# A change to a kernel

A Trainium2 kernel in raw Bass. Each change is traced through the code before it is run; then its result is given, and at the end why.

## The inputs

From the reference program:

~~~python
D_MODEL = 1024
BATCH = 1
SEQ = 256
DEPTH = 1
CHUNK = 64
Q_BLOCK = 128
HEAD_DIM = 64
D_MIX = D_MODEL
SB_HEADS = 8
SB_WIDTH = SB_HEADS * HEAD_DIM
RW_WIDTH = D_MIX - SB_WIDTH
RW_HEADS = RW_WIDTH // HEAD_DIM
DECAY_LORA = 64
AAA_LORA = 64
GATE_LORA = 128
RW_PROJ = 3 * RW_WIDTH + DECAY_LORA + AAA_LORA + GATE_LORA
PROJ_WIDTH = 3 * SB_WIDTH + RW_PROJ
D_FF = 2816
FFN_HALF = 0.5
RMS_EPS = 1e-6
LNX_EPS = 64e-5
GRID_W = 64
CTX_LEN = 256
EPS = 1e-6
N_HEADS = 8
HEAD_DIM_2 = D_MODEL // 16
QK_W = N_HEADS * 2 * HEAD_DIM_2
V_W = N_HEADS * 2 * HEAD_DIM_2
ATTN_SCALE = HEAD_DIM_2 ** -0.5
ROT_FREQS = HEAD_DIM_2 // 4
ROPE_BASE = 10000.0
LAMBDA_STD = 0.1
F_GROUPS = 4
F_GROUP_DIM = D_MODEL // 8
F_W = F_GROUPS * F_GROUP_DIM
Q_OFF = 0
K_OFF = Q_OFF + QK_W
V_OFF = K_OFF + QK_W
F_OFF = V_OFF + V_W
GA_OFF = F_OFF + F_W
GF_OFF = GA_OFF + D_MODEL
PROJ_W = GF_OFF + D_MODEL
N_GROUPS = 4
EXPERTS_PER_GROUP = 4
N_EXPERTS = N_GROUPS * EXPERTS_PER_GROUP
def setup_inputs(seed=0):
    out = dict(first_inputs(seed))
    for name, value in second_inputs(seed + 1).items():
        if name != "x":
            out[name + "_2"] = value
    return out
def setup_inputs(seed=0):
    import zlib
    import numpy as np
    out = dict(_drawn_inputs(seed))
    spreads = {}
    factors = {'sb_q_norm': 3.624,
     'sb_k_norm': 3.914,
     'rw_w2': 5.597,
     'rw_a0': 3.681,
     'rw_k_k': 4.615,
     'rw_k_a': 3.308,
     'rw_ln_w': 3.91,
     'rw_ln_b': 8.0,
     'norm_ffn2': 3.319,
     'b_mod_2': 3.524,
     'norm1_g_2': 8.0,
     'norm2_g_2': 6.545,
     'lam_q1_2': 64.0,
     'lam_k1_2': 64.0,
     'lam_q2_2': 5.192,
     'lam_k2_2': 4.702,
     'subln_g_2': 8.0,
     'b_router_group_2': 8.0,
     'b_router_expert_2': 8.0,
     'final_g_2': 8.106}
    for name, (base, spread) in spreads.items():
        noise = np.random.default_rng([zlib.crc32(name.encode()), seed]).standard_normal(out[name].shape)
        drawn = base * np.exp(spread * noise) if base else spread * noise
        out[name] = __import__('jax').numpy.asarray(drawn.astype(out[name].dtype))
    for name, factor in factors.items():
        out[name] = (out[name] * factor).astype(out[name].dtype)
    return out
~~~

## The kernel

This version passes the check below. Parts that the changes do not touch are left out, as marked.

~~~python
from contextlib import ExitStack
import numpy as np
import concourse.bass as bass
from concourse import mybir
P = 128
F32 = mybir.dt.float32
F32R = mybir.dt.float32r
U32 = mybir.dt.uint32
ACT = mybir.ActivationFunctionType
ALU = mybir.AluOpType
AX_X = mybir.AxisListType.X
T = 256
TT = T // P
D = 1024
KT = D // P
# ... lines 16 to 18 left out
CH = 64
NCH = T // CH
E = 16
# ... lines 22 to 28 left out
RING = 6
# ... lines 30 to 76 left out
    put("iota", np.tile(np.arange(64), (P, 1)))
# ... lines 78 to 116 left out
def build(nc, a, out):
    ctx = ExitStack()
    with ctx:
# ... lines 120 to 150 left out
        for group, events in shared.items():
# ... lines 152 to 155 left out
        def S(name):
            group = base.get(name, (name, 0))[0]
            if group not in sems:
                sems[group] = ctx.enter_context(nc.semaphore(group))
            return sems[group]
        def W(name, n):
            before = base.get(name, (name, 0))[1]
            return S(name), n + before if before else n
        def sb(name, shape):
            return ctx.enter_context(nc.sbuf_tensor(name, shape, F32))
# ... lines 166 to 173 left out
        hall, hall_r = with_r("hall", [P, 2, KT, T])
# ... lines 175 to 177 left out
        small = sb("small", [P, 72])
        c_pad = sb("c_pad", [P, KT, 32])
        ps = ctx.enter_context(nc.psum_tensor("ps", [P, 8, 512], F32))
        def C(name):
            at, n = CONSTS[name]
            return cst[:, at:at + n]
# ... lines 184 to 186 left out
        def A(blk, n=1024, off=0):
            return arena[:, blk * 1024 + off:blk * 1024 + off + n]
        def AR(blk, n=1024, off=0):
            return arena_r[:, blk * 1024 + off:blk * 1024 + off + n]
        def tiles(blk, k=4, n=T, off=0):
            return A(blk, k * n, off).rearrange("p (k n) -> p k n", k=k)
        ident, ones, head_mean = C("ident"), C("ones"), C("head_mean")
        def slot(n):
            return ring[:, (n % RING) * SLOT:(n % RING + 1) * SLOT]
        def cols(n):
            return slot(n).rearrange("p (k n) -> p k n", k=KT)
# ... lines 198 to 212 stand in the diff
            return AR(blocks[n % HI_RING], SLOT)
        def lo(n):
            return ring_r[:, (n % RING) * SLOT:(n % RING + 1) * SLOT]
        def n_split(n):
            return n if n < N_WIN else n - (N_FFN2 - N_WIN)
        def win_hi(j):
            block = (23, 21, 17, 25, None, 23, 25, None, 25, None, 7, 25, 5)[j]
            whole = gb_r[:, :, :].rearrange("p g n -> p (g n)") if block is None else AR(block, SLOT)
# ... lines 221 to 229 left out
        def at(static, it, per):
            return static if it is None else it * per + static
# ... lines 232 to 247 left out
        N_EXP = N_O2 + 4
# ... lines 249 to 266 left out
        xn = A(25, 2048).rearrange("p (t n) -> p t n", t=TT)
# ... lines 268 to 304 left out
        q_all = hall[:, 1]
# ... lines 306 to 314 left out
        heads_sq, heads_rms = hall[:, 0], hall[:, 1]
        dft_mid = A(2, 2048).rearrange("p (t g n) -> p t g n", t=TT, g=4)
        four_hi, four_lo = (AR(j).rearrange("p (k n) -> p k n", k=4) for j in (13, 14))
        heads_hi, heads_lo, y_mix_hi, y_mix_lo = (AR(j, 2048).rearrange("p (k n) -> p k n", k=8)
                                                  for j in (23, 25, 2, 4))
        y_mix = A(4, 2048).rearrange("p (k n) -> p k n", k=8)
        gated = A(6, 2048).rearrange("p (t n) -> p t n", t=TT)
        SLOTS = 64
        w_route, row_f = A(9, 160).rearrange("p (k n) -> p k n", k=KT), A(9, 1044, 160)[0:1, :]
        h_sel = A(0).rearrange("p (k n) -> p k n", k=KT)
# ... lines 325 to 333 stand in the diff
        zero_blk = A(7, 128)
        EPS_COL, LNX_COL = C("eps")[:, 0:1], C("eps")[:, 1:2]
        def banks(b0):
            return ps[:, b0:b0 + 2, :].rearrange("p b (f n) -> p (b f) n", f=2)
        block = ctx.enter_context(nc.Block())
        w_four = a["w_four_out_2"].rearrange("(k p) n -> p k n", p=P)
        w_gu = [a[k].rearrange("e (c p k) n -> e c p k n", c=2, p=P) for k in ("w_exp_gate_2", "w_exp_up_2")]
        w_dn = a["w_exp_down_2"].rearrange("e (c p k) n -> e c p k n", c=2, p=P)
# ... lines 342 to 346 left out
        def _(sp):
            def load(n, src, it=None, per=0):
                if n >= RING:
                    sp.wait_ge(*W("w_used", at(n - RING + 1, it, per)))
                view = slot(n).rearrange("p (k n) -> p k n", k=src.shape[1])
                sp.dma_start(view, src).then_inc(S(f"w_in_slot{n % RING}"), 16)
            def c256(name, c):
                return w_cols[name][:, :, bass.ds(c * 256, 256)]
# ... lines 355 to 370 left out
            for t in range(TT):
                sp.dma_start(x[:, t, :], a["x"][t * P:(t + 1) * P, :]).then_inc(S(f"x_in{t}"), 16)
# ... lines 373 to 382 left out
            for j, c in enumerate(W2_ORDER):
                load(N_WIN2 + j, c256("w_in_2", c))
            for c in range(2):
                load(N_FO + c, w_four[:, :, c * 512:(c + 1) * 512])
            for c in range(4):
# ... lines 388 to 420 stand in the diff
            sp.wait_ge(*W("stored", 16 * 2))
        @block.gpsimd
        def _(pool):
            pool.memset(c_pad[:, :, :], 0.0).then_inc(S("c_zero"), 1)
            pool.wait_ge(*W("c_zero", 1))
# ... lines 426 to 429 left out
            pool.wait_ge(*W("w_used", N_FFN1 + 3 * FFC))
# ... lines 431 to 434 left out
            for j in range(5, 10):
                pool.wait_ge(*W("win_hi", j + 1))
                pool.tensor_tensor(lo_cols(N_WIN + j), cols(N_WIN + j), win_hi(j), ALU.subtract).then_inc(
# ... lines 438 to 440 left out
            for m in (inv_t, inv_tt):
                pool.tensor_copy(m, C("eye_st").unsqueeze(1).broadcast_to([P, 16, CH])).then_inc(S("inv_init"), 1)
            pool.wait_ge(*W("sb_expo", 4))
            for level in range(6):
                for t in range(TT):
                    if level >= 2:
                        pool.wait_ge(*W("inv_x", 2 * (level - 2) + t + 1))
                        pool.wait_ge(*W("tt_added", 2 * (level - 2) + t + 1))
                    s8 = slice(8 * t, 8 * t + 8)
                    pool.tensor_tensor(level_a[level % 2][:, s8, :], ab_t[:, s8, :],
                                       C("levels")[:, level * CH:(level + 1) * CH].unsqueeze(1).broadcast_to(
                                           [P, 8, CH]), ALU.mult).then_inc(S("level_a"), 1)
# ... lines 453 to 461 stand in the diff
                pe.wait_ge(*W(f"w_in_slot{n % RING}", at(16 * (n // RING + 1), it, 16 * per // RING)))
            def split_weight(n, it=None, per=0):
                pe.wait_ge(*W("w_lo", at(n_split(n) + 1, it, per)))
            def mm(out_, lhsT, rhs, start=True, stop=True, group=False):
                return pe.matmul(out_, lhsT, rhs, start=start, stop=stop, skip_group_check=group)
            def norm_transposes(tag, b0=0, src=None):
                for t in range(TT):
                    pe.wait_ge(*W(tag + "_scaled", t + 1))
                    for k in range(KT):
                        m = pe.transpose(ps[:, b0 + k // 2, (k % 2) * T + t * P:(k % 2) * T + (t + 1) * P],
                                         (xn if src is None else src)[:, t, k * P:(k + 1) * P], ident)
# ... lines 473 to 477 left out
            def mm3(out_, w, h, start=True, stop=True, group=False):
                for i, j in ((0, 0), (1, 0), (0, 1)):
                    m = pe.matmul(out_, w[i], h[j], start=start and i + j == 0, stop=stop and j == 1,
                                  skip_group_check=group)
                return m
            def ffn(n0, tag):
                def half(n, bank, it, first=False):
# ... lines 485 to 492 left out
                    m.then_inc(S("w_used"), 1)
                def down(i, it=None):
# ... lines 495 to 507 left out
                    m.then_inc(S("w_used"), 1)
# ... lines 509 to 527 left out
            def out_rows(n0, c):
# ... lines 529 to 537 left out
                m.then_inc(S("w_used"), 1)
            def mod_part(i):
# ... lines 540 to 553 left out
                m.then_inc(S("w_used"), 1)
# ... lines 555 to 568 left out
            def gate_sums(j):
                row = slice(32 * j, 32 * j + 1)
                bank = (2, 3, 0, 1)[j]
                for g in range(2):
# ... lines 573 to 575 left out
                    m = mm(ps[:, bank, g * 256:(g + 1) * 256], ones[row, :], gate_bias[row, g, :], start=False,
                           group=True)
# ... lines 578 to 675 left out
            def sb_scores(p):
# ... lines 677 to 684 left out
                for h in range(2):
                    rows_ = slice(h * HD, (h + 1) * HD)
                    m = mm(ps[:, 2 * g + h, 256:384], kn[rows_, p, P:T], q_sb[rows_, p, P:T], start=False,
                           group=True)
# ... lines 689 to 874 left out
            mm(ps[:, 1, 0:2], ones, small[:, 34:36]).then_inc(S("lam_sum"), 1)
# ... lines 876 to 923 left out
            for c in range(2):
# ... lines 925 to 931 left out
                m.then_inc(S("w_used"), 1)
            for c in range(4):
# ... lines 934 to 942 left out
                m.then_inc(S("w_used"), 1)
            for c in range(4):
# ... lines 945 to 955 left out
                m.then_inc(S("w_used"), 1)
# ... lines 957 to 959 left out
            for t in range(TT):
                for k in range(KT):
                    mm(ps[:, 0, 32 * t:32 * t + 20], hall[:, 1, k, t * P:(t + 1) * P], w_route[:, k, :],
                       start=k == 0, stop=False)
                m = mm(ps[:, 0, 32 * t:32 * t + 20], ones[0:1, :], row_f[:, 1024:1044], start=False)
            m.then_inc(S("logits"), 1)
            pe.wait_ge(*W("chosen", 1))
            before = C("causal")[:, 0:P]
            sel = rt(4).rearrange("p (t e) -> p t e", t=TT)
            mm(ps[:, 1, 0:16], before, sel[:, 0, :])
            mm(ps[:, 1, 16:32], before, sel[:, 1, :], stop=False)
            mm(ps[:, 1, 16:32], ones, sel[:, 0, :], start=False)
            mm(ps[:, 1, 32:48], ones, sel[:, 0, :], stop=False)
            mm(ps[:, 1, 32:48], ones, sel[:, 1, :], start=False).then_inc(S("places"), 1)
            pe.wait_ge(*W("zeros", 1))
            pe.wait_ge(*W("x4_done", 4))
# ... lines 976 to 1013 stand in the diff
                                       h_sel[:, 4 * c + k, e * SLOTS:(e + 1) * SLOTS], two[e][:, k, :],
# ... lines 1015 to 1040 stand in the diff
                                m = mm(ps[e * SLOTS:(e + 1) * SLOTS, 2 + h, :],
                                       hs_t[:, 2 * c + f, e * SLOTS:(e + 1) * SLOTS],
                                       two[e][:, f, h * 512:(h + 1) * 512], start=c == 0 and f == 0,
# ... lines 1044 to 1051 stand in the diff
        @block.scalar
        def _(act):
            def f(out_, in_, func, **kw):
                return act.activation(out_, in_, func, **kw)
            def fetch(func):
                f(small[:, 70:71], EPS_COL, func)
            def norm(tag):
                for t in range(TT):
# ... lines 1060 to 1063 left out
                    f(xn[:, t, :], x[:, t, :], ACT.Square, accum_out=ssum[:, t:t + 1]).then_inc(S(tag + "_ss"), 1)
                    act.wait_ge(*W(tag + "_ss", t + 1))
                    f(rstd[:, t:t + 1], ssum[:, t:t + 1], ACT.Sqrt, scale=1.0 / D, bias=EPS_COL).then_inc(
                        S(tag + "_root"), 1)
            def norm_cols(tag, gain, shift=None, b0=0, c=1):
                for k in range(4, 8):
                    act.wait_ge(*W(tag + "_turned", k // 2 + 1))
                    f(hall[:, c, k, :], ps[:, b0 + k // 2, (k % 2) * T:(k % 2 + 1) * T], ACT.Identity,
                      scale=gain(k), bias=shift(k) if shift else 0.0).then_inc(S(tag + "_cols_a"), 1)
            def norm_cols_hi(tag, gain):
                for k in range(KT):
                    act.wait_ge(*W(tag + "_turned", k // 2 + 1))
                    f(h_hi[:, k, :], ps[:, 4 + k // 2, (k % 2) * T:(k % 2 + 1) * T], ACT.Copy,
                      scale=gain(k)).then_inc(S(tag + "_hi"), 1)
            def split(n, it=None, per=0):
                act.wait_ge(*W(f"w_in_slot{n % RING}", at(16 * (n // RING + 1), it, 16 * per // RING)))
                if n_split(n) >= HI_RING and not N_FFN2 <= n < N_FFN2 + HI_RING and n != N_WIN2 + 2:
                    act.wait_ge(*W("w_used", at(n - HI_RING + 1, it, per)))
                f(hi(n), slot(n), ACT.Copy).then_inc(S("w_hi"), 1)
# ... lines 1083 to 1096 left out
            def ffn(n0, tag):
                def chunk(i, it=None):
                    act.wait_ge(*W("w_used", at(n0 + n_gate(i) + 1, it, 6)))
# ... lines 1100 to 1114 left out
            def high_in(j):
                n = N_WIN + j
                act.wait_ge(*W(f"w_in_slot{n % RING}", 16 * (n // RING + 1)))
                f(win_hi(j), cols(n), ACT.Copy).then_inc(S("win_hi"), 1)
# ... lines 1119 to 1129 left out
            def copy_out(j):
                act.wait_ge(*W("w_used", N_WIN + j + 1))
# ... lines 1132 to 1142 left out
                f(o, bank, ACT.Copy).then_inc(S("win_copied"), 1)
# ... lines 1144 to 1159 left out
            f(w_in_, cum, ACT.Exp, scale=-DECAY).then_inc(S("decays"), 1)
            f(w_inv, cum, ACT.Exp, scale=DECAY).then_inc(S("decays"), 1)
            act.wait_ge(*W("cum", 2))
            f(w_ex, sig_w, ACT.Exp, scale=-DECAY).then_inc(S("decays"), 1)
            act.wait_ge(*W("decays", 1))
            f(w_end, w_in_.rearrange("p k (c n) -> p k c n", n=CH)[:, :, :, CH - 1], ACT.Copy).then_inc(
# ... lines 1166 to 1295 left out
            def ctx_columns():
                act.wait_ge(*W("mod_cols", 3))
                act.wait_ge(*W("ctx_turned", 4))
                for k in range(4, 8):
                    f(ctx_h[:, k, :], ps[:, 4 + k // 2, (k % 2) * T:(k % 2 + 1) * T], ACT.Identity,
                      scale=mod(5, k), bias=mod(4, k)).then_inc(S("ctx_cols_a"), 1)
                act.wait_ge(*W("ctx_cols_v", 4))
                act.wait_ge(*W("ctx_cols_a", 4))
                f(both_hi[:, 0], ctx_h, ACT.Copy).then_inc(S("ctx_high"), 1)
            def ctx_keys(j):
                act.wait_ge(*W("ctx_part", j + 1))
                f(k_all[:, 2 * j:2 * j + 2, 0:T], ps[:, j, :].rearrange("p (f n) -> p f n", f=2), ACT.Copy).then_inc(
# ... lines 1308 to 1317 left out
            f(both_hi[:, 1], hall[:, 1], ACT.Copy).then_inc(S("n4_high"), 1)
# ... lines 1319 to 1321 left out
            for j in range(22):
                act.wait_ge(*W("w_used", N_WIN2 + j + 1))
# ... lines 1324 to 1327 left out
                if j < 8:
                    if j >= 2:
                        act.wait_ge(*W("roped", j - 1))
                    f(rope_raw[j % 2], halves(3 + j) if j < 3 else ps[:, 6:8, T:2 * T] if j == 3 else halves(b0),
                      ACT.Copy).then_inc(S("w2_copied"), 1)
                elif j < 12:
                    f(v_all[:, :, (j - 8) * 256:(j - 7) * 256], banks(b0), ACT.Copy).then_inc(S("w2_copied"), 1)
                else:
                    o = f_t if j < 14 else ga if j < 18 else gf
                    first = 2 * ((j - 12) % 2 if j < 14 else (j - 14) % 4)
                    f(o[:, first:first + 2, :], halves(b0), ACT.Copy).then_inc(S("w2_copied"), 1)
# ... lines 1339 to 1342 left out
            def attend(h):
                for t in range(TT):
# ... lines 1345 to 1348 left out
                    for i in range(2):
                        f(probs[n % 4][:, i, :], ps[:, 4 + 2 * t + i, :], ACT.Exp, scale=HD ** -0.5,
                          bias=small[:, 28 + 2 * t + i:29 + 2 * t + i],
                          accum_out=small[:, 36 + 2 * (n % 4) + i:37 + 2 * (n % 4) + i]).then_inc(S("att_p"), 1)
            def keep_head(h):
                act.wait_ge(*W("att_o", h + 1))
                f(heads[:, h, :], ps[:, 1, 0:T], ACT.Copy).then_inc(S("heads_kept"), 1)
# ... lines 1356 to 1359 left out
            f(small[:, 32:34], ps[:, 1, 0:2], ACT.Exp).then_inc(S("lam_exp"), 1)
            for h in range(8):
# ... lines 1362 to 1365 left out
                for t in range(TT):
# ... lines 1367 to 1369 left out
                    f(att_t[h % 2][:, :, t * P:(t + 1) * P], ps[:, 2 + t, :].rearrange("p (k n) -> p k n", k=4),
                      ACT.Copy).then_inc(S("att_t"), 1)
# ... lines 1372 to 1384 left out
            for t in range(TT):
                for g in range(2):
                    act.wait_ge(*W("dft_1", 2 * t + g + 1))
                    f(dft_mid[:, t, 2 * g:2 * g + 2, :], halves(2 * t + g), ACT.Copy).then_inc(S("dft_mid"), 1)
            for g in range(2):
# ... lines 1390 to 1392 left out
                f(four_t[:, 2 * g:2 * g + 2, :], halves(g), ACT.Copy).then_inc(S("four_t"), 1)
                act.wait_ge(*W("four_t", g + 1))
                f(four_hi[:, 2 * g:2 * g + 2, :], four_t[:, 2 * g:2 * g + 2, :], ACT.Copy).then_inc(S("four_hi"), 1)
# ... lines 1396 to 1399 left out
            for n in range(N_AO, N_O2):
                split(n)
                if n == N_AO:
                    for j in range(2):
                        s4 = slice(4 * j, 4 * j + 4)
                        act.wait_ge(*W("heads_normed", j + 1))
                        f(heads_hi[:, s4, :], heads[:, s4, :], ACT.Copy).then_inc(S("heads_hi"), 1)
            for c in range(4):
                s2 = slice(2 * c, 2 * c + 2)
                split(N_O2 + c)
                act.wait_ge(*W("y_mix", c + 1))
                f(y_mix_hi[:, s2, :], y_mix[:, s2, :], ACT.Copy).then_inc(S("y_mix_hi"), 1)
# ... lines 1412 to 1424 stand in the diff
                for k in range(4, 8):
                    f(h_sel[:, k, :], ps[:, 3, (k - 4) * P:(k - 3) * P], ACT.Identity, scale=mod(3, k),
# ... lines 1427 to 1442 stand in the diff
                f(gated[:, t, :], x[:, t, :], ACT.Square, accum_out=ssum[:, t:t + 1]).then_inc(S("n6_ss"), 1)
                act.wait_ge(*W("n6_ss", t + 1))
                f(rstd[:, t:t + 1], ssum[:, t:t + 1], ACT.Sqrt, scale=1.0 / D, bias=EPS_COL).then_inc(
                    S("n6_root"), 1)
        @block.vector
        def _(v):
# ... lines 1449 to 1453 left out
            stt, ts, tt = v.scalar_tensor_tensor, v.tensor_scalar, v.tensor_tensor
            def norm_rows(tag):
                for t in range(TT):
                    v.wait_ge(*W(tag + "_root", t + 1))
                    link(v.reciprocal(rstd[:, t:t + 1], rstd[:, t:t + 1]))
                    o, src = xn[:, t, :], x[:, t, :]
                    if tag == "n5":
                        o = o.rearrange("q (c k p) -> q c k p", c=2, k=4)
                        src = src.rearrange("q (c p k) -> q c k p", c=2, k=4)
                    ts(o, src, rstd[:, t:t + 1], None, ALU.mult).then_inc(S(tag + "_scaled"), 1)
            def split(n, it=None, per=0):
                v.wait_ge(*W("w_hi", at(n_split(n) + 1, it, per)))
                tt(lo(n), slot(n), hi(n), ALU.subtract).then_inc(S("w_lo"), 1)
            def norm_cols_lo(tag, gain):
                for k in range(KT):
                    v.wait_ge(*W(tag + "_hi", (k // 2 + 1) * 2))
                    stt(h_lo[:, k, :], ps[:, 4 + k // 2, (k % 2) * T:(k % 2 + 1) * T], gain(k), h_hi[:, k, :],
                        ALU.mult, ALU.subtract).then_inc(S(tag + "_lo"), 1)
            def norm_cols(tag, gain, shift=None, b0=0, c=1):
                for k in range(4):
                    v.wait_ge(*W(tag + "_turned", k // 2 + 1))
                    src = ps[:, b0 + k // 2, (k % 2) * T:(k % 2 + 1) * T]
# ... lines 1476 to 1481 left out
            def add_rows(tag, used, scale):
                tile_0_of = {"x1_done": 1, "x2_done": 2, "x3_done": 3}
                for t in range(TT):
                    v.wait_ge(*(W("w_used", used) if t else W("tile_0", tile_0_of[tag])))
                    for h in range(2):
                        s = slice(h * 512, (h + 1) * 512)
                        stt(x[:, t, s], ps[:, 4 + 2 * t + h, :], scale, x[:, t, s], ALU.mult, ALU.add).then_inc(
                            S(tag), 1)
            def ffn(n0, tag):
                def chunk(i, it=None):
# ... lines 1492 to 1494 left out
                    v.wait_ge(*W("w_used", at(n0 + n_up(i) + 1, it, 6)))
                    v.wait_ge(*W(tag + "_silu", at(i + 1, it, 2)))
                    if i >= 2:
                        v.wait_ge(*W("w_used", at(n0 + n_down(i - 2) + 1, it, 6)))
# ... lines 1499 to 1505 left out
                    tt(h_low, h, h_high, ALU.subtract).then_inc(S(tag + "_hidden"), 1)
# ... lines 1507 to 1523 left out
            def mod_columns():
                for q, r, j, gain in ((0, 0, 0, None), (0, 1, 4, None), (1, 0, 1, "norm1_g_2"),
# ... lines 1526 to 1528 left out
                    if q < 2:
                        turned = ps[:, 0, q * 256:(q + 1) * 256].rearrange(
                            "p (h j r) -> p j h r", h=2, j=4)[:, :, :, r]
                        two = lambda m: m.rearrange("p (j h) -> p j h", h=2)
                        m = tt(two(c_), turned, two(vec[:, at_b:at_b + 8]), ALU.add)
                    else:
                        for h in range(2):
# ... lines 1536 to 1538 left out
                            two = lambda m: m.rearrange("p (c k) -> p c k", c=2)
                            m = tt(two(c_[half_]), turned, two(vec[half_, at_b:at_b + 8]), ALU.add)
                    if gain:
                        g0 = VEC_AT[gain][0]
                        link(m)
                        stt(c_, c_, 1.0, vec[:, g0:g0 + 8], ALU.add, ALU.mult).then_inc(S("mod_cols"), 1)
            def low_in(j):
                n = N_WIN + j
                v.wait_ge(*W("win_hi", j + 1))
                tt(lo_cols(n), slot(n).rearrange("p (k n) -> p k n", k=KT), win_hi(j), ALU.subtract).then_inc(S("win_lo_v"), 1)
# ... lines 1549 to 1554 left out
            ts(small[:, 20:21], V("sb_q_norm"), 0.125, None, ALU.mult).then_inc(S("q_gain"), 1)
# ... lines 1556 to 1631 left out
            for sem, ab, rb, b0 in (("gram_b", ab_t, rb_t, 0), ("gram_k", ak_t, rk_t, 4)):
                for j in range(4):
                    v.wait_ge(*W(sem, j + 1))
                    src = ps[:, b0 + j, :].rearrange("p (i w n) -> p i w n", w=2, n=CH)
# ... lines 1636 to 1800 left out
            def four_rest(g):
                v.wait_ge(*W("four_hi", g + 1))
                tt(four_lo[:, 2 * g:2 * g + 2, :], four_t[:, 2 * g:2 * g + 2, :], four_hi[:, 2 * g:2 * g + 2, :],
                   ALU.subtract).then_inc(S("four_lo"), 1)
# ... lines 1805 to 1812 left out
            for j in range(2):
# ... lines 1814 to 1817 left out
                stt(ho, ho, small[:, 44:45], heads_rms[:, s4, :], ALU.mult, ALU.mult).then_inc(S("heads_normed"), 1)
# ... lines 1819 to 1821 left out
                tt(heads_lo[:, s4, :], ho, heads_hi[:, s4, :], ALU.subtract).then_inc(S("heads_lo"), 1)
            v.wait_ge(*W("gates_sig", 2))
            for c in range(2):
                v.wait_ge(*W("w_used", N_FO + c + 1))
# ... lines 1826 to 1829 left out
            for c in range(4):
# ... lines 1831 to 1833 left out
                v.wait_ge(*W("w_used", N_AO + c + 1))
# ... lines 1835 to 1838 left out
                tt(y_mix_lo[:, s2, :], y_mix[:, s2, :], y_mix_hi[:, s2, :], ALU.subtract).then_inc(
                    S("y_mix_lo"), 1)
            def add_gated(tag, gate, b0, used=None):
                for t in range(TT):
                    v.wait_ge(*(W("moe_sum", t + 1) if used is None else W("w_used", used) if t else
# ... lines 1844 to 1865 left out
            v.wait_ge(*W("logits", 1))
# ... lines 1867 to 1869 left out
            tt(r4(6), r4(0), b4(r1(2)), ALU.subtract).then_inc(S("route_max"), 1)
# ... lines 1871 to 1881 left out
            tt(r1(8), r1(15), r1(12), ALU.subtract).then_inc(S("route_diff"), 1)
# ... lines 1883 to 1895 left out
            link(ts(rt(21), rt(4), 1.0, 1e6, ALU.subtract, ALU.mult))
            link(tt(rt(20), rt(20), rt(21), ALU.add))
            turned = lambda m: m.rearrange("p (t e) -> p e t", t=TT)
            for r in range(4):
                tab = lambda m: m[:, 32 * r:32 * r + 32].rearrange("p (e t) -> p e t", t=TT)
                ts(tab(pos_tab), turned(rt(20)), -float(SLOTS * r), None, ALU.add).then_inc(S("tables"), 1)
                v.tensor_copy(tab(gate_tab), turned(rt(19))).then_inc(S("tables"), 1)
            ts(pos_tab[:, 128:136], C("iota")[:, 0:8], 0.0, None, ALU.mult).then_inc(S("tables"), 1)
            ts(gate_tab[:, 128:136], C("iota")[:, 0:8], 0.0, None, ALU.mult).then_inc(S("tables"), 1)
            link(v.tensor_reduce(rt(22, 1), ps[:, 1, 32:48], AX_X, ALU.max))
            for r in range(1, 4):
                m = ts(rt(23, 4)[:, r:r + 1], rt(22, 1), float(SLOTS * r), None, ALU.is_gt)
            link(m)
            link(v.tensor_reduce(rt(22, 1), rt(23, 4)[:, 1:4], AX_X, ALU.add))
            link(ts(rt(22, 1), rt(22, 1), 1.0, None, ALU.add))
            v.tensor_copy(n_rounds.bitcast(U32), rt(22, 1)).then_inc(S("rounds"), 1)
            v.wait_ge(*W("tables", 10))
            def build_pick(i):
                for t in range(TT):
                    for e in range(2):
# ... lines 1916 to 1951 stand in the diff
                v.wait_ge(*W("n6_root", t + 1))
                link(v.reciprocal(rstd[:, t:t + 1], rstd[:, t:t + 1]))
                stt(xn[:, t, :].rearrange("p (b n) -> p b n", b=2), x[:, t, :].rearrange("p (b n) -> p b n", b=2),
                    rstd[:, t:t + 1], ps[:, 0:2, :], ALU.mult, ALU.mult).then_inc(S("final"), 1)
def kernel(**inputs):
# ... lines 1957 to 1961 left out
    for name in MATRICES:
        m = np.asarray(inputs[name])
        arrays[name] = np.ascontiguousarray(m.reshape(m.shape[-2:] if m.shape[0] == 1 and m.ndim == 3 else m.shape[1:]))
    aps = {name: nc.dram_tensor("in_" + name, m.shape, F32, kind="ExternalInput").ap() for name, m in arrays.items()}
# ... lines 1966 to 1969 left out
~~~

## The check

Each version is built for the chip and then run in the instruction-level simulator with its race detector on. The run must end, and the outputs must be finite and agree with the reference within bounds. A version can fail by a data race, a semaphore race, a deadlock, NaN or inf, wrong values, a read of memory that it has not written, or a refusal by the build. The simulator fills memory that was never written with NaN and refuses most reads of bytes that still belong to an earlier tile.

## Change 1, to the kernel above

~~~diff
--- before.py
+++ after.py
@@ -198,15 +198,21 @@
         def rows(n):
             return slot(n).rearrange("p (k n) -> p k n", k=2)
         PAIR = 12
-        def exp_slot(m):
+        def exp_slot(m, u):
+            if u and m < 2:
+                return hall[:, m].rearrange("p k n -> p (k n)")
             if m < RING:
                 return slot(N_EXP + m)
             return A(11 + 2 * (m - RING), SLOT)
-        def exp_loaded(m):
+        def exp_loaded(m, u):
+            if u and m < 2:
+                return S(f"w_in_hall{m}"), 0
             if m < RING:
                 s = (N_EXP + m) % RING
                 return S(f"w_in_slot{s}"), 16 * len(range(s, N_EXP, RING))
             return S(f"w_in_more{m - RING}"), 0
+        def nth(n, pair, u, per=1):
+            return pair * (2 * per) + (u * per + n)
         def hi(n):
             blocks = (15, 13, 17) if n < N_WIN2 else (15, 0, 17) if n < N_GATES else (
                 (19, 0, 21) if n < N_FO else (11, 21, 6))
@@ -325,9 +331,11 @@
         hs, hs_t = A(1, 512), A(1, 512, 512).rearrange("p (k n) -> p k n", k=4)
         def by_twos(m, order):
             return m.rearrange(f"q (c {order}) -> q c f p", c=2, f=2)
-        y_e = A(2)
-        pick, pick_g = (A(3, 256, j).rearrange("p (t n) -> p t n", t=TT) for j in (0, 256))
-        pick_t = A(3, 256, 512).rearrange("p (t n) -> p t n", t=TT)
+        y_hi, y_lo = (AR(j).rearrange("p (h n) -> p h n", h=2) for j in (2, 5))
+        pick, pick_t = (AR(3, 256, j).rearrange("p (t n) -> p t n", t=TT) for j in (0, 512))
+        pick_s = A(3, 256, 256).rearrange("p (t n) -> p t n", t=TT)
+        gates_now, gate_s = small[:, 52:56], small[:, 50:51]
+        xn_hi, xn_lo = (AR(j, 2048).rearrange("p (t n) -> p t n", t=TT) for j in (23, 25))
         pos_tab, gate_tab = A(4, 136), A(4, 136, 136)
         n_rounds = A(4, 1, 272)
         rt = lambda j, n=32: A(8, n, 32 * j)
@@ -388,33 +396,40 @@
                 load(N_AO + c, c256("w_attn_out_2", c))
             for c in range(4):
                 load(N_O2 + c, r256("w_out_2", c))
-            def expert_pair(e0, it, first=False):
+            def expert_pair(e0, pair, u):
                 def load_expert(m, src):
-                    if first and m < RING:
+                    if pair is None and u == 0 and m < RING:
                         sp.wait_ge(*W("w_used", N_EXP + m - RING + 1))
-                    elif first:
+                    elif pair is None and u == 0:
                         if m == RING:
                             sp.wait_ge(*W("y_mix_lo", 4))
                             sp.wait_ge(*W("w_used", N_EXP))
+                    elif pair is None and m < 2:
+                        if m:
+                            sp.wait_ge(*W("logits", 1))
                     else:
-                        sp.wait_ge(*W("w_used", it * PAIR + (N_EXP + m - PAIR + 1)))
-                    sp.dma_start(exp_slot(m).rearrange("p (k n) -> p k n", k=src.shape[1]), src).then_inc(
-                        exp_loaded(m)[0], 16)
+                        ago = 2 if m < 2 else 1
+                        sp.wait_ge(*W("w_used", nth(N_EXP + m - PAIR * ago + 1, 0 if pair is None else pair, u, PAIR)))
+                    sp.dma_start(exp_slot(m, u).rearrange("p (k n) -> p k n", k=src.shape[1]), src).then_inc(
+                        exp_loaded(m, u)[0], 16)
                 for w in range(2):
                     for c in range(2):
                         for e in range(2):
                             load_expert(4 * w + 2 * c + e,
-                                        w_gu[w][bass.ds(e0 + e, 1), c, :, :, :].squeeze(0))
+                                        w_gu[w][bass.ds(e0 + (2 * u + e), 1), c, :, :, :].squeeze(0))
                 for c in range(2):
                     for e in range(2):
-                        load_expert(8 + 2 * c + e, w_dn[bass.ds(e0 + e, 1), c, :, :, :].squeeze(0))
-            expert_pair(0, 0, True)
-            with sp.Fori(1, E // 2 - 1) as pair:
-                expert_pair(pair * 2, pair)
+                        load_expert(8 + 2 * c + e, w_dn[bass.ds(e0 + (2 * u + e), 1), c, :, :, :].squeeze(0))
+            for u in range(2):
+                expert_pair(0, None, u)
+            with sp.Fori(1, E // 4 - 1) as pair:
+                for u in range(2):
+                    expert_pair(pair * 4, pair, u)
             sp.wait_ge(*W("rounds", 1))
             n_r = sp.value_load(n_rounds[0:1, 0:1].bitcast(U32), min_val=1, max_val=4)
-            with sp.Fori(E // 2 - 1, n_r * (E // 2)) as i:
-                expert_pair((i % (E // 2)) * 2, i)
+            with sp.Fori(E // 4 - 1, n_r * (E // 4)) as pair:
+                for u in range(2):
+                    expert_pair((pair % (E // 4)) * 4, pair, u)
             sp.wait_ge(*W("final", 2))
             for t in range(TT):
                 sp.dma_start(out[t * P:(t + 1) * P, :], xn[:, t, :]).then_inc(S("stored"), 16)
@@ -453,9 +468,17 @@
             pool.wait_ge(*W("inv_x", 12))
             pool.memset(A(20, 2048), 0.0).then_inc(S("u_zero"), 1)
             pool.wait_ge(*W("x4_done", 4))
-            pool.memset(y_e, 0.0).then_inc(S("y_kept_v"), 1)
-            pool.memset(pick_t, 0.0).then_inc(S("pick_t"), 1)
             pool.memset(zero_blk, 0.0).then_inc(S("zeros"), 1)
+            pool.wait_ge(*W("zeros", 1))
+            for h in range(2):
+                pool.tensor_copy(y_hi[:, h, :].rearrange("p (k n) -> p k n", k=4),
+                                 zero_blk.unsqueeze(1).broadcast_to([P, 4, P])).then_inc(S("y_zero"), 1)
+                pool.tensor_copy(y_lo[:, h, :].rearrange("p (k n) -> p k n", k=4),
+                                 zero_blk.unsqueeze(1).broadcast_to([P, 4, P])).then_inc(S("y_zero"), 1)
+            pool.tensor_copy(pick_t, zero_blk.unsqueeze(1).broadcast_to([P, TT, P])).then_inc(S("y_zero"), 1)
+            pool.wait_ge(*W("n5_turned", 4))
+            pool.wait_ge(*W("xn_hi", 1))
+            pool.tensor_tensor(xn_lo, xn, xn_hi, ALU.subtract).then_inc(S("xn_lo"), 1)
         @block.tensor
         def _(pe):
             def weight(n, it=None, per=0):
@@ -976,38 +999,36 @@
             for b in range(4):
                 m = mm(ps[:, 4 + b, :], zero_blk, cst[:, 0:512], stop=False, group=True)
             m.then_inc(S("gathered"), 1)
-            def scatter(i, sem=None):
-                pe.wait_ge(*W("y_kept_v", i + 1))
-                pe.wait_ge(*W("y_kept_a", i + 1))
-                pe.wait_ge(*W("pick_t", i + 1))
+            def scatter(sem=None):
                 for t in range(TT):
                     for h in range(2):
-                        m = mm(ps[:, 4 + 2 * t + h, :], pick_t[:, t, :], y_e[:, h * 512:(h + 1) * 512], start=False,
-                               stop=False, group=True)
+                        for y in (y_hi, y_lo):
+                            m = mm(ps[:, 4 + 2 * t + h, :], pick_t[:, t, :], y[:, h, :], start=False, stop=False,
+                                   group=True)
                     if sem:
                         m.then_inc(S(sem), 1)
-            def expert_weight(m, i):
-                sem, before = exp_loaded(m)
-                pe.wait_ge(sem, i * 16 + (before + 16))
+            def expert_weight(m, pair, u):
+                sem, before = exp_loaded(m, u)
+                pe.wait_ge(sem, pair * 16 + (before + 16) if m < 2 else nth(before + 16, pair, u, 16))
             pe.wait_ge(*W("rounds", 1))
             n_r = pe.value_load(n_rounds[0:1, 0:1].bitcast(U32), min_val=1, max_val=4)
             def gather():
                 for k in range(KT):
                     for t in range(TT):
-                        m = mm(ps[:, 2 + k // 4, (k % 4) * P:(k % 4 + 1) * P], xn[:, t, k * P:(k + 1) * P],
-                               pick[:, t, :], start=t == 0, stop=t == 1)
+                        for z in (xn_hi, xn_lo):
+                            m = mm(ps[:, 2 + k // 4, (k % 4) * P:(k % 4 + 1) * P], z[:, t, k * P:(k + 1) * P],
+                                   pick[:, t, :], start=t == 0 and z is xn_hi, stop=t == 1 and z is xn_lo)
                     if k % 4 == 3:
                         m.then_inc(S("gathered"), 1)
-            pe.wait_ge(*W("picked", 1))
-            gather()
-            with pe.Fori(0, n_r * (E // 2)) as i:
-                pe.wait_ge(*W("h_sel_v", i * 4 + 4))
-                pe.wait_ge(*W("h_sel_a", i * 4 + 4))
+            def turn(pair, u):
+                n = lambda a, per=1: nth(a, pair, u, per)
+                pe.wait_ge(*W("h_sel_v", n(4, 4)))
+                pe.wait_ge(*W("h_sel_a", n(4, 4)))
                 for w in range(2):
                     for c in range(2):
-                        two = [exp_slot(4 * w + 2 * c + e).rearrange("p (k n) -> p k n", k=4) for e in range(2)]
+                        two = [exp_slot(4 * w + 2 * c + e, u).rearrange("p (k n) -> p k n", k=4) for e in range(2)]
                         for e in range(2):
-                            expert_weight(4 * w + 2 * c + e, i)
+                            expert_weight(4 * w + 2 * c + e, pair, u)
                         for k in range(4):
                             for e in range(2):
                                 m = mm(ps[e * SLOTS:(e + 1) * SLOTS, w, :],
@@ -1015,26 +1036,31 @@
                                        start=c == 0 and k == 0, stop=c == 1 and k == 3, group=True)
                                 if k == 3:
                                     m.then_inc(S("w_used"), 1)
-                pe.wait_ge(*W("picked", i + 2))
-                pe.wait_ge(*W("y_kept_v", i + 1))
-                pe.wait_ge(*W("y_kept_a", i + 1))
+                pe.wait_ge(*W("picked", n(2)))
+                pe.wait_ge(*W("y_kept_v", n(0)))
+                pe.wait_ge(*W("y_kept_a", n(0)))
                 gather()
-                pe.wait_ge(*W("hs", i + 1))
+                pe.wait_ge(*W("hs", n(1)))
                 for k in range(4):
                     m = pe.transpose(ps[:, 0, k * P:(k + 1) * P], hs[:, k * P:(k + 1) * P], ident)
                 m.then_inc(S("hs_turned"), 1)
-                scatter(i)
-                pe.wait_ge(*W("picked_g", i + 1))
+                pe.wait_ge(*W("pick_t", n(0)))
+                scatter()
+                pe.wait_ge(*W("picked_s", n(1)))
                 for t in range(TT):
-                    m = pe.transpose(ps[:, 1, t * P:(t + 1) * P], pick_g[:, t, :], ident)
+                    pe.transpose(ps[:, 1, t * P:(t + 1) * P], pick_s[:, t, :], ident)
+                for t in range(TT):
+                    for e in range(2):
+                        m = mm(ps[e * SLOTS:(e + 1) * SLOTS, 1, T:T + 1], pick_s[:, t, e * SLOTS:(e + 1) * SLOTS],
+                               gates_now[:, 2 * e + t:2 * e + t + 1], start=t == 0, stop=t == 1, group=True)
                 m.then_inc(S("pick_turned"), 1)
-                pe.wait_ge(*W("hs_t", i + 1))
-                pe.wait_ge(*W("h_sel_v", i * 4 + 8))
-                pe.wait_ge(*W("h_sel_a", i * 4 + 8))
+                pe.wait_ge(*W("hs_t", n(1)))
+                pe.wait_ge(*W("h_sel_v", n(8, 4)))
+                pe.wait_ge(*W("h_sel_a", n(8, 4)))
                 for c in range(2):
-                    two = [exp_slot(8 + 2 * c + e).rearrange("p (k n) -> p k n", k=2) for e in range(2)]
+                    two = [exp_slot(8 + 2 * c + e, u).rearrange("p (k n) -> p k n", k=2) for e in range(2)]
                     for e in range(2):
-                        expert_weight(8 + 2 * c + e, i)
+                        expert_weight(8 + 2 * c + e, pair, u)
                     for f in range(2):
                         for h in range(2):
                             for e in range(2):
@@ -1044,8 +1070,17 @@
                                        stop=c == 1 and f == 1, group=True)
                                 if f == 1 and h == 1:
                                     m.then_inc(S("w_used"), 1)
-                pe.wait_ge(*W("pick_t", i + 2))
-            scatter(n_r * (E // 2), "moe_sum")
+            pe.wait_ge(*W("xn_lo", 1))
+            pe.wait_ge(*W("y_zero", 5))
+            pe.wait_ge(*W("picked", 1))
+            gather()
+            with pe.Fori(0, n_r * (E // 4)) as pair:
+                for u in range(2):
+                    turn(pair, u)
+            pe.wait_ge(*W("y_kept_v", n_r * (E // 2)))
+            pe.wait_ge(*W("y_kept_a", n_r * (E // 2)))
+            pe.wait_ge(*W("pick_t", n_r * (E // 2)))
+            scatter("moe_sum")
             for h in range(2):
                 m = mm(ps[:, h, :], ones[0:1, :], row_f[:, h * 512:(h + 1) * 512])
             m.then_inc(S("final_gain"), 1)
@@ -1412,13 +1447,13 @@
             fetch(ACT.Sqrt)
             norm("n5")
             norm_cols("n5", lambda k: mod(3, k), lambda k: mod(2, k), 4)
+            act.wait_ge(*W("n5_scaled", 2))
+            f(xn_hi, xn, ACT.Copy).then_inc(S("xn_hi"), 1)
             fetch(ACT.Exp)
             act.wait_ge(*W("route_max", 1))
             f(rt(7, 8), rt(6, 8), ACT.Exp).then_inc(S("route_exp"), 1)
             act.wait_ge(*W("route_diff", 1))
             f(rt(9, 2), rt(8, 2), ACT.Exp).then_inc(S("route_exp"), 1)
-            act.wait_ge(*W("y_kept_v", 1))
-            act.sem_inc(S("y_kept_a"), 1)
             act.wait_ge(*W("rounds", 1))
             n_r = act.value_load(n_rounds[0:1, 0:1].bitcast(U32), min_val=1, max_val=4)
             def select():
@@ -1427,16 +1462,21 @@
                       bias=mod(2, k)).then_inc(S("h_sel_a"), 1)
             act.wait_ge(*W("gathered", 3))
             select()
-            with act.Fori(0, n_r * (E // 2)) as i:
-                act.wait_ge(*W("w_used", i * 12 + (N_EXP + 4)))
+            def turn(pair, u):
+                n = lambda a, per=1: nth(a, pair, u, per)
+                act.wait_ge(*W("w_used", n(N_EXP + 4, 12)))
                 f(by_twos(hs, "f p"), by_twos(ps[:, 0, :], "p f"), ACT.Silu).then_inc(S("hs_silu"), 1)
-                act.wait_ge(*W("w_used", i * 12 + (N_EXP + 8)))
-                act.wait_ge(*W("gathered", i * 2 + 5))
+                act.wait_ge(*W("w_used", n(N_EXP + 8, 12)))
+                act.wait_ge(*W("gathered", n(5, 2)))
                 select()
-                act.wait_ge(*W("hs_turned", i + 1))
+                act.wait_ge(*W("hs_turned", n(1)))
                 f(hs_t, ps[:, 0, :].rearrange("p (k n) -> p k n", k=4), ACT.Copy).then_inc(S("hs_t"), 1)
-                act.wait_ge(*W("w_used", i * 12 + (N_EXP + 12)))
-                f(y_e[:, 0:512], ps[:, 2, :], ACT.Copy).then_inc(S("y_kept_a"), 1)
+                act.wait_ge(*W("gate_s", n(1)))
+                act.wait_ge(*W("w_used", n(N_EXP + 12, 12)))
+                f(y_hi, ps[:, 2:4, :], ACT.Copy, scale=gate_s).then_inc(S("y_kept_a"), 1)
+            with act.Fori(0, n_r * (E // 4)) as pair:
+                for u in range(2):
+                    turn(pair, u)
             fetch(ACT.Sqrt)
             for t in range(TT):
                 act.wait_ge(*W("x5_done", 2 * (t + 1)))
@@ -1916,36 +1956,41 @@
                         p_ = pos_tab[:, bass.ds(i * 4 + (2 * e + t), 1)]
                         m = ts(pick[:, t, e * SLOTS:(e + 1) * SLOTS], C("iota"), p_, None, ALU.is_equal)
                 m.then_inc(S("picked"), 1)
-            def build_pick_g(i):
+            def build_pick_s(i):
                 for t in range(TT):
                     for e in range(2):
                         p_ = pos_tab[:, bass.ds(i * 4 + (2 * e + t), 1)]
-                        g_ = gate_tab[:, bass.ds(i * 4 + (2 * e + t), 1)]
-                        m = ts(pick_g[:, t, e * SLOTS:(e + 1) * SLOTS], C("iota"), p_, g_, ALU.is_equal, ALU.mult)
-                m.then_inc(S("picked_g"), 1)
+                        ts(pick_s[:, t, e * SLOTS:(e + 1) * SLOTS], C("iota"), p_, None, ALU.is_equal)
+                v.tensor_copy(gates_now, gate_tab[:, bass.ds(i * 4, 4)]).then_inc(S("picked_s"), 1)
             def select():
                 for k in range(4):
                     ts(h_sel[:, k, :], ps[:, 2, k * P:(k + 1) * P], mod(3, k), mod(2, k), ALU.mult,
                        ALU.add).then_inc(S("h_sel_v"), 1)
             build_pick(0)
-            build_pick_g(0)
+            build_pick_s(0)
             v.wait_ge(*W("gathered", 3))
             select()
             build_pick(1)
             v.wait_ge(*W("rounds", 1))
             n_r = v.value_load(n_rounds[0:1, 0:1].bitcast(U32), min_val=1, max_val=4)
-            with v.Fori(0, n_r * (E // 2)) as i:
-                v.wait_ge(*W("w_used", i * 12 + (N_EXP + 8)))
-                v.wait_ge(*W("hs_silu", i + 1))
+            def turn(pair, u):
+                n = lambda a, per=1: nth(a, pair, u, per)
+                v.wait_ge(*W("w_used", n(N_EXP + 8, 12)))
+                v.wait_ge(*W("hs_silu", n(1)))
                 tt(by_twos(hs, "f p"), by_twos(hs, "f p"), by_twos(ps[:, 1, :], "p f"), ALU.mult).then_inc(S("hs"), 1)
-                v.wait_ge(*W("gathered", i * 2 + 5))
+                v.wait_ge(*W("gathered", n(5, 2)))
                 select()
-                build_pick(i + 2)
-                v.wait_ge(*W("pick_turned", i + 1))
+                build_pick(n(2))
+                v.wait_ge(*W("pick_turned", n(1)))
+                v.tensor_copy(gate_s, ps[:, 1, T:T + 1]).then_inc(S("gate_s"), 1)
                 v.tensor_copy(pick_t, ps[:, 1, 0:T].rearrange("p (t n) -> p t n", t=TT)).then_inc(S("pick_t"), 1)
-                build_pick_g(i + 1)
-                v.wait_ge(*W("w_used", i * 12 + (N_EXP + 12)))
-                v.tensor_copy(y_e[:, 512:1024], ps[:, 3, :]).then_inc(S("y_kept_v"), 1)
+                build_pick_s(n(1))
+                v.wait_ge(*W("gate_s", n(1)))
+                v.wait_ge(*W("y_kept_a", n(1)))
+                stt(y_lo, ps[:, 2:4, :], gate_s, y_hi, ALU.mult, ALU.subtract).then_inc(S("y_kept_v"), 1)
+            with v.Fori(0, n_r * (E // 4)) as pair:
+                for u in range(2):
+                    turn(pair, u)
             add_gated("x5_done", 1, 4)
             v.wait_ge(*W("final_gain", 1))
             for t in range(TT):
~~~

### Trace

1. Hunks in order.
   - `exp_slot(m, u)` and `exp_loaded(m, u)` put odd turns' weights 0 and 1 in `hall[:, m]`, on `w_in_hall{m}`. `nth` gives counts of a two-turn loop.
   - Buffers: `y_hi` is block 2, `y_lo` block 5, `pick` and `pick_t` become F32R in block 3, and `pick_s` replaces `pick_g`. `gates_now` and `gate_s` lie in `small`, `xn_hi` in blocks 23-24, and `xn_lo` over `xn` in 25-26.
   - SP: `expert_pair(e0, pair, u)`, four experts per trip.
   - Pool: zero copies on `y_zero`, then `xn_lo`.
   - PE: scatter and gather with high and low parts, a gate column at `ps[:, 1, T:T + 1]`, waits moved, the last `pick_t` wait gone.
   - ACT: `xn_hi`, then `y_hi` scaled by `gate_s`.
   - Vector: `build_pick_s`, `gate_s`, `pick_t`, `y_lo`.

2. Do the turn counts hold? `nth(n, pair, u, per)` is `pair*2*per + u*per + n`. For pair 0, u 0, `n(N_EXP + 4, 12)` is N_EXP+4. For pair 0, u 1 it is N_EXP+16, and for pair 3, u 1 it is N_EXP+88, which is turn 7: 84+4. `n(5, 2)` gives 5, 7, 19 and `n(4, 4)` gives 4, 8, 32. All match one turn index i = 2*pair+u.

3. Do the weight loads match? In turn 0, m from 0 to 11 use ring and extra slots. In turn 1, m=0 and 1 go to `hall`, and m=2 waits for `nth(N_EXP + 2 - 12 + 1, 0, 1, 12)` = N_EXP+3, which is turn 0's third use. For pair 1, u 0, m=0, `ago` is 2, so the wait is 24+N_EXP-23 = N_EXP+1, the use two turns back. PE increments `w_used` in order of m. `expert_weight` counts 16 per trip for m<2 and 32 per trip otherwise. Each semaphore gets a new DMA only after the old weight is used.

4. Is `hall` free for them? For m=1, SP waits on `logits`, whose matmuls are the last printed readers of `hall[:, 1]`. For m=0 there is no new wait, but SP has already waited for `y_mix_lo` 4 and `w_used` N_EXP. The printed use of `hall[:, 0]`, `heads_sq`, comes before `heads_normed` and so before those. Left-out lines may hold other names for it; nothing printed uses it later.

5. Can SP hang? Turn 1's m=2 waits on PE's turn 0, whose twelve weights are already issued. The fixed loop runs pairs 1 and 2, then SP waits on `rounds`, which needs no SP action from there. The last loop starts at 3 and runs to 4*n_r, matching PE's 0 to 4*n_r. Expert numbers are `(pair % 4)*4 + 2u + e`, the same as table column 4i inside each group of 32.

6. Is the first data of each new buffer written? Pool makes four copies into `y_hi` and `y_lo` and one into `pick_t`, five increments, and PE waits for `y_zero` 5. `xn_hi` waits for `n5_scaled` 2. The in-place `xn_lo` waits for both `n5_turned` 4 and `xn_hi` 1, so PE's transposes and ACT's read are done. PE waits for `xn_lo` before `gather()`. Pool touches SBUF only. The tables are 136 wide; the last `build_pick(33)` reads to column 135.

7. Is the gate column sound? PE writes `ps[e*64:(e+1)*64, 1, T:T+1]` with start at t=0 for each e. The two halves lie in different quadrants, so one half's start clears nothing of the other's. The PSUM page of the Trainium skill says that only bits are cleared, so the transposed columns 0 to 255 keep their data. `gates_now` is overwritten only in `build_pick_s(n(1))`, after `pick_turned`.

8. `y_hi` and `y_lo`: ACT waits for `gate_s` and for `w_used` N_EXP+12 of the turn, which stands after that turn's `scatter()` on PE. Vector waits for `y_kept_a` before reading banks 2 and 3, so the two engines do not meet there. The next gather into those banks waits for `y_kept_v` and `y_kept_a` n(0). `stt` has one PSUM tensor input. These close.

9. Bank 1 across turns. In turn i Vector runs `v.wait_ge(*W("pick_turned", n(1)))`, then reads `ps[:, 1, T:T + 1]` and `ps[:, 1, 0:T]`, incrementing `gate_s` and `pick_t`. Before the change PE ended each turn with `pe.wait_ge(*W("pick_t", i + 2))`; the pool memset supplied the first count, so this was Vector's copy of turn i. That line is gone. What takes its place before bank 1 is written again?

10. PE, end of turn 0: it increments `pick_turned` to 1, waits for `hs_t` 1, `h_sel_v` 8 and `h_sel_a` 8, and runs the down matmuls into banks 2 and 3. Turn 1 starts with waits for `h_sel_v` 8 and `h_sel_a` 8, already met. The w=0 matmuls write bank 0, then the w=1 matmuls write `ps[e * SLOTS:(e + 1) * SLOTS, w, :]`, all of bank 1. The waits for `y_kept_v` 1, `y_kept_a` 1 and `pick_t` 1 come only after these.

11. Could an indirect order exist? `h_sel_v` 8 comes from Vector's `select()`, before its `pick_turned` wait. `hs_t` comes from ACT after `hs_turned`, with no dependence on `gate_s`. Weights 0 to 7 come by SP, whose waits are on `w_used`, which only PE increments. `picked` 3 is waited for after the w=1 loop, and comes from `build_pick(n(2))`, also before the bank 1 reads. Nothing orders Vector's `gate_s` and `pick_t` reads of turn i before PE's bank 1 writes of turn i+1.

12. What does that mean on the chip? The PSUM page of the Trainium skill says that a TensorE write and a VectorE read in one bank and quadrant at once raise a collision, and a late read would also take up-projection sums as the pick table. Usually the down matmuls and bank 0 matmuls give Vector time, but time is no order. It repeats at every turn boundary, u 0 to u 1 and across the back edge.

13. Remaining places: the final scatter waits for `y_kept_v`, `y_kept_a` and `pick_t` at 8*n_r, so `final_gain` writes bank 1 in order there. The free columns of `small` and the `shared` list are left out and not judged.

14. Weighing: counts, loads, start-up zeros and the in-place `xn_lo` hold. The one fault found is the removed end-of-turn wait, leaving PE's w=1 writes to bank 1 unordered against Vector's `pick_t` and `gate_s` reads. Values would probably be right on a normal schedule, so the race detector should be what stops the run, at the first turn boundary. The forecast is a data race.

Verdict before the run: it fails with a data race (chance of passing: 10 in 100).

### Result

The version failed with a data race.

~~~text
PsumBankConflict: PSUM bank conflict (core 0): PE WRITE(ps) and the earlier DVE READ(ps) both use PSUM bank 1, partitions 0-31, and nothing orders them: the earlier instruction is DVE instruction #635 and engine PE is only synchronized with DVE instructions through #629.
Prior Instruction I-9493 : DVE TensorCopy out=[dt.float32r@arena_r_52_set+3584:[[27648, 128], [1, 256]]] in=[dt.float32@ps_set+512:[[4096, 128], [1, 256]]]  update:S[pick_t]++1
Current Instruction I-7077 :  PE Matmult wait:S[w_in_slot0]>=R[PE_tmp_7074] out=[dt.float32@ps_set+512:[[4096, 64], [1, 512]]] in=[dt.float32@ring_set+10240:[[12288, 128], [1, 512]], dt.float32@arena_set:[[27648, 128], [1, 64]]] start_tensor_calc=True stop_tensor_calc=False tile_size=(128, 64) tile_position=(0, 0) 
~~~

## Trying a fix

Steps 9 to 11 found it. DVE #635 is the `pick_t` copy from bank 1; PE, synchronized only through #629, issues the first w=1 matmul. The removed end-of-turn wait set it off. `pick_t` n(0) must precede w=1, and then still covers `scatter()`.

~~~diff
--- before.py
+++ after.py
@@ -1026,4 +1026,6 @@
                 pe.wait_ge(*W("h_sel_a", n(4, 4)))
                 for w in range(2):
+                    if w:
+                        pe.wait_ge(*W("pick_t", n(0)))
                     for c in range(2):
                         two = [exp_slot(4 * w + 2 * c + e, u).rearrange("p (k n) -> p k n", k=4) for e in range(2)]
@@ -1045,5 +1047,4 @@
                     m = pe.transpose(ps[:, 0, k * P:(k + 1) * P], hs[:, k * P:(k + 1) * P], ident)
                 m.then_inc(S("hs_turned"), 1)
-                pe.wait_ge(*W("pick_t", n(0)))
                 scatter()
                 pe.wait_ge(*W("picked_s", n(1)))
~~~

In turn i the wait asks for i copies, so both bank 1 reads of turn i-1 precede w=1; turn 0 asks for zero. Vector's copy needs only `pick_turned`, which PE has already issued, so no cycle arises. The moved wait still precedes `scatter()`. The remaining risk is a fault that the first one hid: the `hall` loads, the back edge, or left-out uses of `small`. Passing is likely. Chance of passing: 88 in 100.

The patched version passed the check.

The run confirms the cause and passes with no second fault; the patched version was not run on a chip. The patch cures the fault. It holds PE at w=1, so the w=0 overlap stays; no part of the change is given up, and no other bank 1 write needs mending. One correction: "needs only `pick_turned`" is too narrow, since `hs_silu`, `gathered` and `w_used` waits precede that copy. Earlier PE and ACT work meets them, so no cycle follows. The "both bank 1 reads" are those for `gate_s` and `pick_t`; Vector's third bank 1 read, the product into `hs`, comes earlier in the turn and is covered too.

## Why change 1 failed

The rule is the one that the PSUM page of the Trainium skill gives: TensorE writing and VectorE reading one bank and quadrant at once raises `PSUM_COLLISION` and can return wrong data. Before the change, `pe.wait_ge(*W("pick_t", i + 2))` at the end of each turn kept the next turn out of bank 1. On a chip the result could be wrong when the two overlap (not run).

The trace in hindsight. The forecast was right. Steps 9 to 11 decided it. Recounting gives the same numbers: N_EXP+88 in turn 7, N_EXP+3 and N_EXP+1 for the loads, `h_sel_v` 8, `picked` 3 and column 135. Step 11 says that SP's waits are on `w_used`; SP also waits for `y_mix_lo`, `logits` and `rounds`, none of which comes after Vector's bank 1 reads of a turn, so its conclusion stands. Step 4 on `hall[:, 0]` rests partly on left-out lines, and step 13 leaves `small` and `shared` unjudged; the patched version passed with all three unchanged. Step 12's "Usually the down matmuls and bank 0 matmuls give Vector time" is a guess about timing. The failing run settles that no hidden order protects bank 1.

To carry over. When a per-turn wait is moved or removed, list every PSUM bank that another engine may still be reading or writing, and check that some wait, direct or through other engines, orders that access before the next turn's first matmul into the same bank and quadrant, not only before the next use of the copied SBUF tile.
